# A change to a kernel

A Trainium2 kernel in raw Bass. Each change is traced through the code before it is run; then its result is given, and at the end why.

## The inputs

From the reference program:

~~~python
D_MODEL = 1024
BATCH = 1
SEQ = 256
DEPTH = 2
DEC_BATCH = 1
DEC_SEQ = 256
PAST_LEN = 128
N_EVEN = (DEPTH + 1) // 2
N_ODD = DEPTH // 2
EPS = 1e-6
SSD_HEADS = 16
SSD_HEAD_DIM = 64
SSD_INNER = SSD_HEADS * SSD_HEAD_DIM
SSD_GROUPS = 2
SSD_HPG = SSD_HEADS // SSD_GROUPS
SSD_STATE = 128
SSD_CONV = 3
SSD_CHUNK = 128
SSD_CONV_DIM = SSD_INNER + 2 * SSD_GROUPS * SSD_STATE
MLA_HEADS = 8
MLA_Q_LORA = 256
MLA_KV_LORA = 128
MLA_NOPE = 128
MLA_ROPE = 64
MLA_V = 128
MLA_QBLOCK = 128
ROPE_THETA = 10000.0
EVEN_IN = SSD_INNER + SSD_CONV_DIM + 2 * SSD_HEADS + MLA_Q_LORA + MLA_KV_LORA + MLA_ROPE
EVEN_MIX = SSD_INNER + MLA_HEADS * MLA_V
GLA_HEADS = 4
GLA_KEY = D_MODEL // 2
GLA_VAL = D_MODEL
GLA_HK = GLA_KEY // GLA_HEADS
GLA_HV = GLA_VAL // GLA_HEADS
GLA_GATE_RANK = 16
GLA_GATE_NORM = 16.0
GLA_CHUNK = 64
ODD_IN = 2 * GLA_KEY + 2 * GLA_VAL + 2 * GLA_GATE_RANK
D_FF = 2816
FFN_CONV = 3
kernel_name = 'hybrid_ssd_mla_gla_encoder'
~~~

The reference program's inputs, by name, type and shape:

~~~text
x_prompt: float32 [1, 256, 1024]
x_sample: float32 [1, 256, 1024]
hyb_w_in: float32 [1, 1024, 3040]
ssd_conv_w: float32 [1, 3, 1536]
ssd_conv_b: float32 [1, 1536]
ssd_a_log: float32 [1, 2, 16]
ssd_dt_bias: float32 [1, 2, 16]
ssd_d: float32 [1, 16]
ssd_norm_w: float32 [1, 1024]
mla_q_norm_w: float32 [1, 256]
mla_w_qb: float32 [1, 256, 1536]
mla_kv_norm_w: float32 [1, 128]
mla_w_kvb: float32 [1, 128, 2048]
hyb_w_out: float32 [1, 2048, 1024]
gla_w_in: float32 [1, 1024, 3104]
gla_w_gk2: float32 [1, 2, 16, 512]
gla_b_gk: float32 [1, 2, 512]
gla_norm_w: float32 [1, 256]
gla_w_out: float32 [1, 1024, 1024]
ffn_w_in: float32 [2, 1024, 5632]
ffn_conv_w: float32 [2, 3, 5632]
ffn_conv_b: float32 [2, 5632]
ffn_w_out: float32 [2, 2816, 1024]
norm_w: float32 [2, 4, 1024]
~~~

## The kernel

This version passes the check below. Parts that the changes do not touch are left out, as marked.

~~~python
from contextlib import ExitStack
import concourse.bass as bass
import numpy as np
from concourse import mybir
F32, F32R = mybir.dt.float32, mybir.dt.float32r
ACT, ALU, AX = mybir.ActivationFunctionType, mybir.AluOpType, mybir.AxisListType
P = 128
D = 1024
KD = D // P
SEQ, NREQ = 256, 2
T = SEQ * NREQ
NBLK = T // P
EPS = 1e-6
HEADS, HDIM = 16, 64
GHEADS = 8
QLORA, NOPE, ROPE, MHEADS = 256, 128, 64, 8
QSCALE = float(NOPE + ROPE) ** -0.5
GLA_HEADS, CH = 4, 64
# ... lines 19 to 21 left out
FF = 2816 // P
# ... lines 23 to 25 left out
BASE, BLOCKS, _at = {}, [], 0
for _n, _c, _k in STREAM:
    BASE[_n] = _at
# ... lines 29 to 35 left out
    slot, after, loads, split_at = [], [], [], {}
# ... lines 37 to 52 left out
LATE = {0: (7,), 1: (7,), 2: (6, 7), 3: (7,)}
# ... lines 54 to 56 left out
PAIRS = KD // 2
# ... lines 58 to 66 left out
CCOLS = {"ident": 0, "maskF": 128, "maskB": 512, "rot": 896, "seldup": 1024, "selrot": 1152}
NCONST = 1280
def build_program(nc, x_in, w_stream, w_gk, params, consts, rope, glac, out):
    ctx = ExitStack()
    with ctx:
        sems = {}
        def sem(name):
            if name not in sems:
                sems[name] = ctx.enter_context(nc.semaphore(name))
            return sems[name]
        def sb(name, cols, dtype=F32, stack=ctx, parts=P):
            return stack.enter_context(nc.sbuf_tensor(name, [parts, cols], dtype))
        xres = sb("xres", KD * T)
        raw, wlo, whi = [], [], []
        def slot(i, stack):
            with ExitStack() as s:
# ... lines 83 to 90 left out
        with ExitStack() as s:
            xtok_late = sb("xtok1", NBLK * T, F32, s)
        with ExitStack() as s:
            vp1 = sb("vp1", NBLK * 2 * P, F32, s)
            prob1 = sb("prob1", 4 * SEQ, F32, s)
        with ExitStack() as s:
            kk1 = sb("kk1", NREQ * NCH * SEQ, F32, s)
        cbuf = [sb(f"cbuf{i}", T) for i in range(4)]
        par = sb("par", NPARAM)
        ident = sb("ident", P)
        ones = sb("ones", SEQ)
        small = sb("small", 16)
        with ExitStack() as s:
            xw_hi = sb("xw_hi", KD * T, F32R, s)
            xw_lo = sb("xw_lo", KD * T, F32R, s)
# ... lines 106 to 114 stand in the diff
            gsq = [sb(f"gsq{i}", T, F32, s) for i in range(4)]
            kk3 = sb("kk3", NREQ * NCH * SEQ, F32, s)
            att = [sb(f"att{i}", NREQ * 2 * SEQ, F32, s) for i in range(2)]
        sb("xw_region", 2 * KD * T)
        with ExitStack() as s:
            zbuf = sb("zbuf", KD * T, F32, s)
            mq = sb("mq", 4 * T, F32, s)
            co_hi = sb("co_hi", MHEADS * T, F32R, s)
            co_lo = sb("co_lo", MHEADS * T, F32R, s)
            cosin = sb("cosin", 2 * T, F32, s)
            cst = sb("cst", NCONST - P, F32, s)
# ... lines 126 to 132 stand in the diff
                sqbuf = [sb(f"sqbuf{i}", T, F32, q) for i in range(2)]
            with ExitStack() as q:
                m_hyb = sb("m_hyb", KD * T, F32, q)
            with ExitStack() as q:
# ... lines 137 to 144 left out
                vp0 = sb("vp0", NBLK * 2 * P, F32, q)
# ... lines 146 to 149 left out
        with ExitStack() as s:
            sb("zbuf_mq", 12 * T, F32, s)
            ebuf = [sb(f"ebuf{i}", 3 * T, F32, s) for i in range(2)] + [ebuf2, ebuf3]
            cbm = sb("cbm", 4 * 3 * SEQ, F32, s)
# ... lines 154 to 162 stand in the diff
            sb("to_kk0", 592, F32, s)
            for i in range(SLOTS, MORE_SLOTS):
                slot(i, s)
        with ExitStack() as s:
            sqx_ffn = sb("sqx_ffn", KD * T, F32, s)
        with ExitStack() as s:
            with ExitStack() as q:
# ... lines 170 to 173 left out
            with ExitStack() as q:
                vtok = sb("vtok", NBLK * D, F32, q)
                with ExitStack() as q2:
                    qt2 = sb("qt2", T, F32, q2)
                    ek2 = sb("ek2", T, F32, q2)
                    qt3 = sb("qt3", T, F32, q2)
                    sb("to_gl_slice_4", 2 * T, F32, q2)
                    ek3 = sb("ek3", T, F32, q2)
# ... lines 182 to 184 left out
                gsum = sb("gsum", 4 * NBLK, F32, q)
                with ExitStack() as q2:
                    qx = [sb(f"qx{i}", NREQ * P, F32, q2) for i in range(2)]
                    diag = sb("diag", 4 * P, F32, q2)
                wgk = sb("wgk", 2 * 4 * P, F32, q)
                wsel = sb("wsel", P, F32, q)
                with ExitStack() as q2:
                    qx += [sb(f"qx{i}", NREQ * P, F32, q2) for i in (2, 3)]
# ... lines 193 to 198 left out
            with ExitStack() as q:
                m_gla = sb("m_gla", KD * T, F32, q)
        bank = [ctx.enter_context(nc.psum_tensor(f"bank{i}", [P, T], F32)) for i in range(8)]
# ... lines 202 to 207 left out
        def prm(name, c=0):
            return par[:, bass.ds(PCOLS[name] + c, 1)]
# ... lines 210 to 229 left out
        w_hi, w_lo, mm = sem("w_hi"), sem("w_lo"), sem("mm_block")
# ... lines 231 to 233 left out
        def load(sp, f):
# ... lines 235 to 239 left out
            elif f >= SLOTS:
                sp.wait_ge(mm, AFTER[f] + 1)
# ... lines 242 to 247 left out
        def lo(eng, engine, f):
            s, n = SLOT[f], BLOCKS[f][3] * P
            eng.wait_ge(w_hi, f + 1)
            engine.tensor_tensor(wlo[s][:, 0:n], raw[s][:, 0:n], whi[s][:, 0:n].bitcast(F32),
                                 ALU.subtract).then_inc(w_lo, 1)
# ... lines 253 to 264 left out
        def product(pe, f, out_ap, a_hi, a_lo, kts=None, k0=0, w0=0, start=True, stop=True, by_chunk=None, r=None,
# ... lines 266 to 269 left out
            for k in range(kts):
# ... lines 271 to 277 left out
                if frees_last and k == 0:
                    first.then_inc(mm, 1)
                if beside and done + k + 1 in beside:
                    beside[done + k + 1]()
            if last_of_block:
                last.then_inc(mm, 1)
# ... lines 284 to 329 left out
        def pe_out_sums(pe, k, r):
            pe.wait_ge(sem("out_acc"), of("out_acc", k) + EARLY[k] - 1)
            pe.wait_ge(sem("out_lsq"), of("out_lsq", k) + len(LATE[k]) * (r + 1))
            for b in (2 * r, 2 * r + 1):
                parts = [sqacc] + [cbuf[2 + i] for i in range(len(LATE[k]))]
# ... lines 335 to 342 left out
        def pe_group(pe, k, name, banks):
            base = BASE[name]
            for r in range(NREQ):
                for c in range(KD):
                    pe.wait_ge(sem("res_lo"), of("res_lo", k) + r * KD + c + 1)
                    for j in range(GROUP[k]):
# ... lines 349 to 352 left out
                        if r == 1 and c == KD - 1:
                            last.then_inc(mm, 1)
# ... lines 355 to 367 left out
        def act_out(act, k, m_tile, between=None):
            name, per = OUT[k]
            base = BASE[name]
            for c in range(EARLY[k]):
# ... lines 372 to 379 left out
                nc.scalar.activation(ck(m_tile, c), obank(k, c)[:], ACT.Copy,
                                     scale=prm("norm", m_norm(k) + c)).then_inc(sem("out_m"), 1)
            his(act, base + EARLY[k] * per)
            nc.scalar.activation(small[:, k + 1:k + 2], prm("eps"), ACT.Sqrt)
            def late(r):
                for i, c in enumerate(LATE[k]):
# ... lines 386 to 391 left out
                    nc.scalar.activation(ckr(m_tile, c, r)[:, 0], late_bank(k, c, r), ACT.Copy,
                                         scale=prm("norm", m_norm(k) + c)).then_inc(sem("out_m"), 1)
            def deviation(r):
                act.wait_ge(sem("out_ss"), of("out_ss", k) + r + 1)
                nc.scalar.activation(small[:, 8 + 2 * r:10 + 2 * r], bank[7][:, 2 * r:2 * r + 2], ACT.Sqrt,
                                     bias=prm("eps"), scale=1.0 / D).then_inc(sem("out_sd"), 1)
# ... lines 398 to 409 left out
        def act_res_high(act, k, r, c0, c1):
            for c in range(c0, c1):
                act.wait_ge(sem("res_x"), of("res_x", k) + r * PAIRS + c // 2 + 1)
                nc.scalar.activation(ckr(xw_hi, c, r)[:, 0], ckr(xres, c, r)[:, 0], ACT.Copy,
                                     scale=prm("norm", x_norm(k) + c)).then_inc(sem("res_hi"), 1)
# ... lines 415 to 418 left out
        def act_res_rstd(act, k, at):
            act.wait_ge(sem("res_ss"), of("res_ss", k) + 1)
            nc.scalar.activation(small[:, 12:16], bank[7][:, 4:8], ACT.Sqrt, bias=prm("eps"),
                                 scale=1.0 / D).then_inc(sem("res_sd"), 1)
# ... lines 423 to 450 left out
        def dve_diagonal(dve, cols, to, first, reciprocals, diagonals):
# ... lines 452 to 455 left out
            nc.vector.tensor_tensor(to.rearrange("p (b x) -> p b x", x=P),
                                    small[:, cols].unsqueeze(2).broadcast_to([P, n, P]),
                                    ident[:].unsqueeze(1).broadcast_to([P, n, P]), ALU.mult).then_inc(
                                        sem(diagonals), 1)
        def dve_res(dve, k, m_tile):
# ... lines 461 to 463 left out
            def scale(r, i):
# ... lines 465 to 469 left out
                nc.vector.tensor_tensor(m, m, rstd_of(r).unsqueeze(1).broadcast_to([P, 2, SEQ]),
                                        ALU.mult).then_inc(sem("res_t"), 1)
            def add(r, i):
                dve.wait_ge(sem("res_t"), of("res_t", k) + r * PAIRS + i + 1)
                x = ckr(xres, 2 * i, r, 2)
                nc.vector.tensor_tensor(x, x, ckr(m_tile, 2 * i, r, 2), ALU.add).then_inc(sem("res_x"), 1)
# ... lines 476 to 489 left out
        def dve_res_low(dve, k, r, c):
            dve.wait_ge(sem("res_hi"), of("res_hi", k) + r * KD + c + 1)
            nc.vector.scalar_tensor_tensor(out=ckr(xw_lo, c, r)[:, 0], in0=ckr(xres, c, r)[:, 0],
                                           scalar=prm("norm", x_norm(k) + c), in1=ckr(xw_hi, c, r)[:, 0].bitcast(F32),
                                           op0=ALU.mult, op1=ALU.subtract).then_inc(sem("res_lo"), 1)
        def dve_res_rstd(dve, k, sqx):
            for r in range(NREQ):
                dve.wait_ge(sem("res_sq"), of("res_sq", k) + (r + 1) * PAIRS)
                nc.vector.tensor_reduce(of_request(sqacc, r),
                                        sqx[:].rearrange("p (c r s) -> p r s c", c=KD, r=NREQ)[:, r], AX.X,
                                        ALU.add).then_inc(sem("res_red"), 1)
# ... lines 501 to 503 left out
        def act_start(act):
            hi(act, 0)
            act.wait_ge(sem("par_in"), 16)
            for r in range(NREQ):
                for c in range(KD):
                    if c % 2 == 0:
                        act.wait_ge(sem(f"x_in{r * PAIRS + c // 2}"), 16)
                    nc.scalar.activation(ckr(xw_hi, c, r)[:, 0], ckr(xres, c, r)[:, 0], ACT.Copy,
                                         scale=prm("norm", x_norm(-1) + c)).then_inc(sem("res_hi"), 1)
# ... lines 513 to 531 left out
        def dve_taps(dve, src, dst, w, n, of, center, taps, count):
            dve.wait_ge(sem(center), count + 1)
            nc.vector.scalar_tensor_tensor(out=req(dst[:])[:, :, 1:SEQ], in0=req(src[:])[:, :, 0:SEQ - 1],
                                           scalar=prm(w, of), in1=req(dst[:])[:, :, 1:SEQ], op0=ALU.mult,
                                           op1=ALU.add).then_inc(sem(taps), 1)
            dve.wait_ge(sem(taps), 2 * count + 1)
            nc.vector.scalar_tensor_tensor(out=req(dst[:])[:, :, 0:SEQ - 1], in0=req(src[:])[:, :, 1:SEQ],
                                           scalar=prm(w, of + 2 * n), in1=req(dst[:])[:, :, 0:SEQ - 1], op0=ALU.mult,
                                           op1=ALU.add).then_inc(sem(taps), 1)
# ... lines 541 to 553 left out
        def act_fin(act, l):
            base = BASE[f"fin{l}"]
            for t in range(FF):
                for u in range(2):
# ... lines 558 to 560 left out
                    nc.scalar.activation(cbuf[u][:], ubuf[u][:], ACT.Identity, bias=prm(f"fb{l}", u * FF + t),
                                         scale=prm(f"fw{l}", 2 * FF + u * FF + t)).then_inc(sem("fin_mid"), 1)
# ... lines 563 to 567 left out
                nc.scalar.activation(cbuf[2][:], cbuf[0][:], ACT.Gelu_apprx_tanh).then_inc(sem("fin_gelu"), 1)
# ... lines 569 to 571 left out
                nc.scalar.activation(ck(g_hi, t), cbuf[3][:], ACT.Copy).then_inc(sem("fin_hi"), 1)
        def dve_fin(dve, l):
            base = BASE[f"fin{l}"]
            def low(t):
                dve.wait_ge(sem("fin_hi"), of("fin_hi", l) + t + 1)
                nc.vector.tensor_tensor(ck(g_lo, t), cbuf[3][:], ck(g_hi, t).bitcast(F32), ALU.subtract).then_inc(
                    sem("fin_lo"), 1)
            for t in range(FF):
                for u in range(2):
                    j = 2 * t + u
                    dve.wait_ge(mm, base + j + 1)
# ... lines 583 to 594 left out
                nc.vector.tensor_tensor(cbuf[3][:], cbuf[2][:], cbuf[1][:], ALU.mult).then_inc(
# ... lines 596 to 607 left out
        def pe_hin(pe):
            base = BASE["hin"]
            pe_start(pe, [hbank(j) for j in range(3)])
            def block(j):
                if j == 22:
                    pe.wait_ge(sem("cb_set"), 16)
# ... lines 614 to 626 left out
            for j in range(2 * SIDE, 24):
                block(j)
                if 0 <= j - TURN0 < NBLK:
# ... lines 630 to 636 left out
        def act_hin(act):
            base = BASE["hin"]
            def conv(t, ft):
                for u in range(2):
# ... lines 641 to 644 left out
                    nc.scalar.activation(cbuf[u][:], ubuf[u][:], ACT.Identity, bias=prm("cb", c),
                                         scale=prm("cw", 12 + c)).then_inc(sem("hin_mid"), 1)
                for u in range(2):
# ... lines 648 to 650 left out
                    nc.scalar.activation(ck(xbc, c), cbuf[u][:], ACT.Silu).then_inc(sem("hin_silu"), 1)
# ... lines 652 to 655 left out
                act.wait_ge(sem("hin_u"), j + 1)
                nc.scalar.activation(ck(zbuf, j - 16), ubuf[j % 2][:], ACT.Silu).then_inc(sem("hin_zsilu"), 1)
            his(act, base)
            act_res_rstd(act, -1, base + 1)
            act_dt(act)
            his(act, base + 2)
            his(act, base + 3)
            act_mla_squares(act)
            turns(act, CONV0, SIDE, conv)
            act_mla_deviation(act)
            act.wait_ge(sem("dt_dve"), 9)
            act.dma_start(at_both[64:128, :].bitcast(F32), at_lo[:].bitcast(F32)).then_inc(sem("at_in"), 16)
            turns(act, SIDE, Z0, conv)
            for j in range(2 * Z0, 24):
                gate(j)
                i = j - TURN0
                if 0 <= i < NBLK:
                    act.wait_ge(sem("xs_T"), 2 * i + 1)
                    nc.scalar.activation(xtok[0][:, i * T:(i + 1) * T], bank[4][:],
                                         ACT.Copy).then_inc(sem("xtok_act"), 1)
# ... lines 676 to 678 left out
        def dve_hin(dve):
            base = BASE["hin"]
            for j in range(4):
                dve.wait_ge(mm, base + j + 1)
                scaled(dve, ck(mq, j), hbank(j)).then_inc(sem("hin_u"), 1)
# ... lines 684 to 686 left out
            def conv(t, ft):
                for u in range(2):
                    c = 2 * t + u - 4
                    dve.wait_ge(mm, base + 2 * t + u + 1)
# ... lines 691 to 693 left out
                for u in range(2):
                    c = 2 * t + u - 4
                    dve_taps(dve, ubuf[u], cbuf[u], "cw", 12, c, "hin_mid", "hin_taps", c)
# ... lines 697 to 701 left out
            for j in range(2 * Z0, 24):
                u = j % 2
                dve.wait_ge(mm, base + j + 1)
# ... lines 705 to 707 left out
                    dve.wait_ge(sem("hin_zsilu"), j - 17)
                scaled(dve, ubuf[u][:], hbank(j)).then_inc(sem("hin_u"), 1)
                if j < 2 * Z0 + 2:
                    dve_mla_rstd(dve, u)
# ... lines 712 to 743 stand in the diff
                                 bias=prm("dtb")[0:64]).then_inc(sem("dt_act"), 1)
            act.wait_ge(sem("dt_act"), 1)
            nc.scalar.activation(cbuf[2][0:64, :], cbuf[2][0:64, :], ACT.Exp, scale=-1.0).then_inc(sem("dt_act"), 1)
            nc.scalar.activation(small[0:64, 0:1], prm("alog")[0:64], ACT.Exp).then_inc(sem("dt_act"), 1)
# ... lines 748 to 756 stand in the diff
                ins.then_inc(sem("dt_dve"), 1)
            def done(k):
                dve.wait_ge(sem("dt_dve"), k)
            dve.wait_ge(sem("dt_act"), 4)
            done(1)
            step(nc.vector.tensor_tensor(dt_f, dt_f, cbuf[3][0:64, :], ALU.add))
            done(2)
            step(nc.vector.tensor_scalar(dta_f, dt_f, small[0:64, 0:1], -1.0, ALU.mult, ALU.mult))
            done(3)
            for r in range(NREQ):
                f = slice(r * SEQ, (r + 1) * SEQ)
                step(nc.vector.tensor_tensor_scan(out=a_f[0:32, f], data0=ones[0:32, 0:SEQ], data1=dta_f[0:32, f],
                                                  initial=0.0, op0=ALU.mult, op1=ALU.add))
                step(nc.vector.tensor_tensor_scan(out=a_f[32:64, f][:, ::-1], data0=ones[32:64, 0:SEQ],
                                                  data1=dta_f[32:64, f][:, ::-1],
                                                  initial=0.0, op0=ALU.mult, op1=ALU.add))
            done(7)
# ... lines 774 to 794 stand in the diff
                pe.wait_ge(sem("hin_silu"), 12)
            else:
                pe.wait_ge(sem("xtok_act"), i)
                pe.wait_ge(sem("xtok_dve"), i)
            for half in range(2):
                for c in range(4):
                    last = nc.tensor.transpose(bank[4 + half][:, c * P:(c + 1) * P],
                                               ck(xbc, half * 4 + c)[:, i * P:(i + 1) * P], ident[:])
                last.then_inc(sem("xs_T"), 1)
            g, r = i // 2, i % 2
            if i:
                pe.wait_ge(sem("cb_set"), 4 * i)
# ... lines 807 to 811 left out
                                        ck(xbc, 10 + g)[:, r * SEQ:(r + 1) * SEQ], start=True, stop=True)
            last.then_inc(sem("cb_mm"), 1)
        def dve_x_turn(dve, i):
            g, r = i // 2, i % 2
# ... lines 816 to 824 stand in the diff
                dve_mla_scale(dve)
# ... lines 826 to 846 stand in the diff
        def pool_ssd(pool):
            def add_square(c):
                pool.wait_ge(sem("ssd_sq"), c + 1)
                if c % 4:
                    if c % 4 > 1:
# ... lines 852 to 894 stand in the diff
                                               in1=bank[4 + c % 2][:], op0=ALU.mult, op1=ALU.add).then_inc(
# ... lines 896 to 908 stand in the diff
        def dve_group_rstd(dve, g):
# ... lines 910 to 934 stand in the diff
                if c >= 3:
                    act.wait_ge(sem("ssd_acc"), group_adds(c - 2))
                nc.scalar.activation(group_rstd[c // 4][:] if c % 4 == 0 else sqbuf[c % 2][:], ck(zbuf, c),
# ... lines 938 to 946 stand in the diff
        def act_group_deviation(act):
            for g in range(2):
                act.wait_ge(sem("ssd_ss"), g + 1)
                nc.scalar.activation(group_rstd[g][:], bank[6 + g][:], ACT.Sqrt, bias=prm("eps"),
                                     scale=2.0 / D).then_inc(sem("ssd_sd"), 1)
        def beside(n):
            return () if n == 0 else (KD - 2, KD - 1) if n == MHEADS - 1 else (n - 1,)
        def dve_ssd_norm(dve, c):
            dve.wait_ge(sem("ssd_rs"), c // 4 + 1)
            nc.vector.tensor_tensor(ck(zbuf, c), ck(zbuf, c), group_rstd[c // 4][:], ALU.mult).then_inc(
                sem("ssd_n"), 1)
        def act_ssd_high(act, c):
            act.wait_ge(sem("ssd_n"), c + 1)
            nc.scalar.activation(ck(xw_hi, c), ck(zbuf, c), ACT.Copy, scale=prm("ssdn", c)).then_inc(
                sem("ssd_hi"), 1)
        def dve_ssd_low(dve, c):
            dve.wait_ge(sem("ssd_hi"), c + 1)
            nc.vector.scalar_tensor_tensor(out=ck(xw_lo, c), in0=ck(zbuf, c), scalar=prm("ssdn", c),
                                           in1=ck(xw_hi, c).bitcast(F32), op0=ALU.mult,
                                           op1=ALU.subtract).then_inc(sem("ssd_lo"), 1)
        def pe_spread(pe, n, first=False):
# ... lines 968 to 1000 stand in the diff
                if n + 3 < HEADS:
                    pe_spread(pe, n + 3)
                if n == HEADS - 1:
                    pe_mla_prep(pe)
# ... lines 1005 to 1010 left out
        def act_mla_squares(act):
            act.wait_ge(sem("hin_u"), 4)
            for i in range(3):
# ... lines 1014 to 1020 stand in the diff
                                     scale=1.0 / n).then_inc(sem("mla_sd"), 1)
        def pe_mla_squares(pe):
            pe.wait_ge(sem("mla_sq"), 3)
            sq = [ebuf[1][:, i * T:(i + 1) * T] for i in range(3)]
# ... lines 1025 to 1027 left out
        def dve_mla_rstd(dve, i):
            dve.wait_ge(sem("mla_sd"), i + 1)
            nc.vector.reciprocal(cbuf[2 + i][:], cbuf[2 + i][:]).then_inc(sem("mla_rs"), 1)
        def dve_mla_scale(dve):
            for i in range(3):
                dve.wait_ge(sem("mla_rs"), min(i, 1) + 1)
                nc.vector.tensor_tensor(ck(mq, 1 + i), ck(mq, 1 + i), cbuf[2 + min(i, 1)][:],
                                        ALU.mult).then_inc(sem("mla_n"), 1)
        def act_mla_prep(act):
            act.wait_ge(sem("mla_n"), 3)
            act.wait_ge(sem("ssd_y"), 8)
            for i in range(2):
                nc.scalar.activation(ck(qn_hi, i), ck(mq, 2 + i), ACT.Copy, scale=prm("qn", i)).then_inc(
                    sem("mla_hi"), 1)
            act.wait_ge(sem("ssd_y"), 12)
            nc.scalar.activation(ckv_hi[:], ck(mq, 1), ACT.Copy, scale=prm("kvn")).then_inc(sem("mla_hi"), 1)
        def dve_mla_low(dve):
            for i, (dst, src, w) in enumerate(((ck(qn_lo, 0), ck(qn_hi, 0), prm("qn", 0)),
                                               (ck(qn_lo, 1), ck(qn_hi, 1), prm("qn", 1)),
                                               (ckv_lo[:], ckv_hi[:], prm("kvn")))):
                dve.wait_ge(sem("mla_hi"), i + 1)
# ... lines 1049 to 1056 stand in the diff
            dve.wait_ge(sem("rope_in"), 16)
            dve.wait_ge(sem("mla_kr"), 1)
            for i in range(2):
                nc.vector.tensor_tensor(kr_part[i][:], bank[2 + i][:], cosin[:, i * T:(i + 1) * T],
                                        ALU.mult).then_inc(sem("mla_kd"), 1)
        def dve_mla_prep(dve):
            dve.wait_ge(sem("mla_kd"), 2)
            dve.wait_ge(sem("ssd_y"), 16)
            for u in range(2):
                on = slice(64 * u, 64 * u + 64)
                nc.vector.tensor_tensor(kre[u][on, :], kr_part[0][on, :], kr_part[1][on, :],
                                        ALU.add).then_inc(sem("mla_kd"), 1)
        def pe_mla(pe):
            base = BASE["mla"]
# ... lines 1071 to 1092 left out
            def by_token(i):
# ... lines 1094 to 1123 left out
            def scores(n):
# ... lines 1125 to 1129 left out
                for r in range(NREQ):
                    keys_of = slice(r * SEQ, (r + 1) * SEQ)
                    for qb in range(2):
# ... lines 1133 to 1135 left out
                        if n == 0 and r == 0 and qb == 0:
                            first.then_inc(mm, 1)
# ... lines 1138 to 1151 left out
            def values(n, frees=False):
# ... lines 1153 to 1156 left out
                for r in range(NREQ):
                    pe.wait_ge(sem("mla_pT_dve" if r else "mla_pT_act"), n + 1)
                    for kb in range(2):
# ... lines 1160 to 1163 left out
                        if frees and r == 0 and kb == 0:
                            last.then_inc(mm, 1)
# ... lines 1166 to 1189 left out
        def act_mla(act):
# ... lines 1191 to 1203 left out
            def soft(n):
# ... lines 1205 to 1208 left out
                for i in range(4):
                    nc.scalar.activation(prob[u][:, i * SEQ:(i + 1) * SEQ],
                                         bank[2 + i // 2][:, (i % 2) * SEQ:(i % 2 + 1) * SEQ], ACT.Exp,
                                         bias=stat[:, 16 * u + 4 + i:16 * u + 5 + i], scale=QSCALE,
# ... lines 1213 to 1247 left out
        def dve_mla(dve):
            def rope(i):
# ... lines 1250 to 1256 left out
                nc.vector.tensor_tensor(qr[:], ubuf[0][:], cosin[:, 0:T], ALU.mult).then_inc(sem("mla_qr"), 1)
            def rotated(i):
                dve.wait_ge(sem("mla_g"), 8 * i + 8)
                nc.vector.tensor_tensor(ubuf[1][:], bank[4][:], cosin[:, T:2 * T], ALU.mult).then_inc(sem("mla_qr"), 1)
# ... lines 1261 to 1398 left out
        def dve_carries(dve):
# ... lines 1400 to 1414 left out
            def add(d, to, a, c, x, n=1):
# ... lines 1416 to 1506 left out
        def dve_zero_keys(dve, n):
            d = n % 2
            for c in ((0, 2) if d == 0 else (1, 3)):
                s0 = CH * (c + 1) if d == 0 else CH * (c - 1)
                nc.vector.memset(kks(n)[:, :, c * SEQ + s0:c * SEQ + s0 + CH], 0.0).then_inc(sem("kk_zero"), 1)
        def dve_keys(dve, n):
# ... lines 1513 to 1520 left out
            step = SEQ + CH
# ... lines 1522 to 1532 left out
            for c in range(NCH):
                if cross(d, c):
                    s0, m, j = cross(d, c)
                    to = kks(n)[:, :, c * SEQ + s0 * CH:c * SEQ + (s0 + m) * CH].rearrange(
# ... lines 1537 to 1646 left out
        def act_gla(act):
# ... lines 1648 to 1665 left out
            def deviation(hd):
                act.wait_ge(sem("gla_ss"), hd + 1)
                at = slice(hd * NBLK, (hd + 1) * NBLK)
                nc.scalar.activation(gsum[:, at], bank[7][:, at], ACT.Sqrt, bias=prm("eps"),
                                     scale=1.0 / (2 * P)).then_inc(sem("gla_sd"), 1)
# ... lines 1671 to 1703 left out
        def dve_gla(dve):
            dve.wait_ge(mm, BASE["gin"] + 25)
            def gated(hd):
                dve.wait_ge(sem("gla_spread"), hd + 1)
                for w in range(2):
                    c = 2 * hd + w
                    if hd:
                        dve.wait_ge(sem("gla_fin"), 2 * c - 2)
                    nc.vector.scalar_tensor_tensor(out=ubuf[w][:], in0=ck(gqkv, 8 + c), scalar=prm("glan", w),
                                                   in1=rstd_bank(hd)[:], op0=ALU.mult, op1=ALU.mult).then_inc(
                                                       sem("gla_fin"), 1)
                    dve.wait_ge(sem("gla_fin"), 2 * c + 1)
                    nc.vector.tensor_tensor(ck(gg, c), ck(gg, c), ubuf[w][:], ALU.mult).then_inc(sem("gla_fin"), 1)
# ... lines 1717 to 1777 left out
        def pool_gla(pool):
            def squares(hd):
                pool.wait_ge(sem("gla_osq"), 2 * hd + 2)
                s0, s1 = gsq[2 * (hd % 2)], gsq[2 * (hd % 2) + 1]
# ... lines 1782 to 1893 left out
def _layout(i):
# ... lines 1895 to 1902 left out
    cols = np.concatenate([misc, kv0 + a(P), q0 + a(QLORA), 1024 + a(1536), a(1024)])
    sample["hin"] = _tiles(i["hyb_w_in"][0], cols)
# ... lines 1905 to 1950 left out
def _constants():
# ... lines 1952 to 1958 left out
    src = np.where(half < ROPE // 2, n + ROPE // 2, n - ROPE // 2)
# ... lines 1960 to 1987 left out
~~~

## The check

Each version is built for the chip and then run in the instruction-level simulator with its race detector on. The run must end, and the outputs must be finite and agree with the reference within bounds. A version can fail by a data race, a semaphore race, a deadlock, NaN or inf, wrong values, a read of memory that it has not written, or a refusal by the build. The simulator fills memory that was never written with NaN and refuses most reads of bytes that still belong to an earlier tile.

## Change 1, to the kernel above

~~~diff
--- before.py
+++ after.py
@@ -106,9 +106,6 @@
         with ExitStack() as s:
             m_ffn = sb("m_ffn", KD * T, F32, s)
         with ExitStack() as s:
-            xdt = [None, None] + [sb(f"xdt{p}", 2 * NBLK * P, F32, s) for p in range(2, PAIRS * 2)]
-            ebuf3 = sb("ebuf3", 3 * T, F32, s)
-        with ExitStack() as s:
             kr_part = [sb(f"kr_part{i}", T, F32, s) for i in range(2)]
         with ExitStack() as s:
             sb("to_xw_chunk_4", 4 * T, F32, s)
@@ -126,7 +123,7 @@
             with ExitStack() as q:
                 with ExitStack() as q2:
                     sb("xs_chunks", 8 * T, F32, q2)
-                    xdt[0:2] = [sb(f"xdt{p}", 2 * NBLK * P, F32, q2) for p in range(2)]
+                    ebuf3 = sb("ebuf3", 3 * T, F32, q2)
                 xbc = sb("xbc", 12 * T, F32, q)
                 xtok = [sb("xtok0", NBLK * T, F32, q), xtok_late]
                 ebuf2 = sb("ebuf2", 3 * T, F32, q)
@@ -154,9 +151,7 @@
             at_both = sb("at_both", T, F32R, s)
             at_lo = sb("at_lo", T, F32R, s, 64)
             ident_r = sb("ident_r", 64, F32R, s)
-            sb("to_dtt", 512 - 64, F32, s)
-            dtt = sb("dtt", NBLK * 64, F32, s)
-            acol = sb("acol", NBLK * 64, F32, s)
+            ucol = sb("ucol", NBLK * 64, F32, s)
         with ExitStack() as s:
             g_hi = sb("g_hi", FF * T, F32R, s)
             g_lo = sb("g_lo", FF * T, F32R, s)
@@ -712,32 +707,24 @@
                 if 0 <= j - TURN0 < NBLK:
                     dve_x_turn(dve, j - TURN0)
                 if j == 20:
-                    dve.wait_ge(sem("xtok_act"), NBLK)
-                    dve.wait_ge(sem("dt_dve"), 12)
-                    dve_xdt(dve, 0)
-                    dve_xdt(dve, 1)
+                    dve.wait_ge(sem("cb_set"), 16)
                 if j == 21:
-                    dve_least(dve, 0)
-                    dve_least(dve, 1)
                     dve_mask(dve, 0)
                 if j == 22:
                     dve_mask(dve, 1)
-                    dve_least(dve, 2)
                     dve_mask(dve, 2)
         def pool_hin(pool):
             for at in range(BASE["hin"], BASE["hin"] + 22):
                 los(pool, at)
-            pool.wait_ge(sem("cb_mm"), NBLK)
-            pool.wait_ge(sem("xtok_act"), NBLK)
-            pool.wait_ge(sem("dt_dve"), 12)
-            pool_xdt(pool, 0, 1)
-            pool_xdt(pool, 1, 1)
+            pool.wait_ge(sem("cb_set"), 16)
             pool_mask(pool, 0)
             pool_mask(pool, 1)
             los(pool, BASE["hin"] + 22)
             pool_mask(pool, 2)
         group_rstd = [rstd, sqacc]
         dt_f, dta_f, a_f = (ebuf[0][0:64, i * T:(i + 1) * T] for i in range(3))
+        u_f = dta_f
+        DT_LEAST = 1e-30
         def act_dt(act):
             act.wait_ge(sem("hin_u"), 1)
             nc.scalar.activation(cbuf[2][0:64, :], mq[0:64, 0:T], ACT.Abs,
@@ -748,9 +735,11 @@
             act.wait_ge(sem("dt_act"), 3)
             nc.scalar.activation(cbuf[3][0:64, :], cbuf[2][0:64, :], ACT.Ln,
                                  bias=ones[0:64, 0:1]).then_inc(sem("dt_act"), 1)
+            act.wait_ge(sem("dt_dve"), 2)
+            nc.scalar.activation(cbuf[2][0:64, :], dt_f, ACT.Ln).then_inc(sem("dt_act"), 1)
         def dve_dt_first(dve):
             dve.wait_ge(sem("hin_u"), 1)
-            nc.vector.tensor_scalar(dt_f, mq[0:64, 0:T], prm("dtb")[0:64], 0.0, ALU.add, ALU.max).then_inc(
+            nc.vector.tensor_scalar(dt_f, mq[0:64, 0:T], prm("dtb")[0:64], DT_LEAST, ALU.add, ALU.max).then_inc(
                 sem("dt_dve"), 1)
         def dve_dt(dve):
             def step(ins):
@@ -774,21 +763,16 @@
             step(nc.vector.tensor_copy(at_both[0:64, :], a_f))
             done(8)
             step(nc.vector.tensor_tensor(at_lo[:], a_f, at_both[0:64, :].bitcast(F32), ALU.subtract))
+            dve.wait_ge(sem("dt_act"), 5)
+            step(nc.vector.tensor_tensor(u_f, cbuf[2][0:64, :], a_f, ALU.subtract))
         def dve_dt_by_token(dve):
             dve.wait_ge(sem("dt_T"), 1)
-            by_token = bank[2][:].rearrange("p (b w n) -> p b w n", b=NBLK, w=2)
-            nc.vector.tensor_copy(dtt[:].rearrange("p (b n) -> p b n", b=NBLK), by_token[:, :, 0, :]).then_inc(
-                sem("dt_dve"), 1)
-            acol4 = acol[:].rearrange("p (b n) -> p b n", b=NBLK)
-            nc.vector.tensor_copy(acol4[:, :, 0:32], by_token[:, :, 1, 0:32]).then_inc(sem("dt_dve"), 1)
-            nc.vector.tensor_scalar(acol4[:, :, 32:64], by_token[:, :, 1, 32:64], -1.0, None, ALU.mult).then_inc(
-                sem("dt_dve"), 1)
+            nc.vector.tensor_copy(ucol[:], bank[2][:, 0:NBLK * 64]).then_inc(sem("dt_dve"), 1)
         def pe_dt_turn(pe):
-            pe.wait_ge(sem("dt_dve"), 7)
+            pe.wait_ge(sem("dt_dve"), 10)
             for b in range(NBLK):
-                for w, src in enumerate((dt_f, a_f)):
-                    last = nc.tensor.transpose(bank[2][:, b * P + w * 64:b * P + w * 64 + 64],
-                                               src[:, b * P:(b + 1) * P], ident[0:64, 0:64])
+                last = nc.tensor.transpose(bank[2][:, b * 64:(b + 1) * 64], u_f[:, b * P:(b + 1) * P],
+                                           ident[0:64, 0:64])
             last.then_inc(sem("dt_T"), 1)
         def pe_x_turn(pe, i):
             if i == 0:
@@ -816,9 +800,10 @@
             dve.wait_ge(sem("xs_T"), 2 * i + 2)
             nc.vector.tensor_copy(xtok[1][:, i * T:(i + 1) * T], bank[5][:]).then_inc(sem("xtok_dve"), 1)
             dve.wait_ge(sem("cb_mm"), i + 1)
-            for d, a, b, s0 in ((0, 0, 256, 0), (0, 256, 384, 384), (1, 0, 128, 0), (1, 128, 384, 256)):
-                at = ((g * 2 + d) * 2 + r) * 384
-                nc.vector.tensor_tensor(cbm[:, at + a:at + b], bank[6][:, s0:s0 + b - a],
+            for d, a, b, s0, to in ((0, 0, 256, 0, 128), (0, 256, 384, 384, 640), (1, 0, 128, 0, 0),
+                                    (1, 128, 384, 256, 384)):
+                at = (2 * g + r) * HEAD_COLS + to
+                nc.vector.tensor_tensor(cbm[:, at:at + b - a], bank[6][:, s0:s0 + b - a],
                                         con("maskB" if d else "maskF", 384)[:, a:b],
                                         ALU.mult).then_inc(sem("cb_set"), 1)
             if i == 0:
@@ -826,21 +811,14 @@
             if i == 2:
                 for h in (slice(0, 64), slice(64, 128)):
                     nc.vector.tensor_copy(ident_r[h, :], ident[h, h]).then_inc(sem("ident_r_set"), 1)
-        def xdt_part(engine, d, p):
-            f0 = d * NBLK * P
-            dt = dtt[:].rearrange("p (b n) -> p b n", b=NBLK)[:, :, d * 32 + 2 * p:d * 32 + 2 * p + 2]
-            return engine.tensor_tensor(
-                xdt[p][:, f0:f0 + NBLK * P].rearrange("p (b h e) -> p b h e", b=NBLK, e=HDIM),
-                xtok[p // 4][:].rearrange("p (b q h e) -> p b q h e", b=NBLK, q=4, h=2)[:, :, p % 4],
-                dt.unsqueeze(3).broadcast_to([P, NBLK, 2, HDIM]), ALU.mult)
-        def dve_xdt(dve, p):
-            xdt_part(nc.vector, 0, p).then_inc(sem("xdt_dve"), 1)
-        def pool_xdt(pool, p, d):
-            xdt_part(nc.gpsimd, d, p).then_inc(sem("xdt_pool"), 1)
+        HEAD_COLS = 768
+        TILES = ((0, 0, 0, 128, 256), (0, 1, 128, 640, 128), (1, 0, 0, 0, 128), (1, 1, 0, 384, 256))
+        def by_request(t, at):
+            return t[:, at:at + 2 * HEAD_COLS].rearrange("p (r x) -> p r x", r=NREQ)
         def pool_mask(pool, n):
-            v, at = n % 4, (n // 8) * 3 * T + 768
-            pool.wait_ge(sem("ssd_exp"), 2 * n + 2)
-            nc.gpsimd.tensor_tensor(ebuf[v][:, 768:1536], ebuf[v][:, 768:1536], cbm[:, at:at + 768],
+            pool.wait_ge(sem("ssd_exp"), 8 * n + 8)
+            e = by_request(ebuf[n % 4], 0)[:, :, 256:512]
+            nc.gpsimd.tensor_tensor(e, e, by_request(cbm, (n // 8) * 2 * HEAD_COLS)[:, :, 256:512],
                                     ALU.mult).then_inc(sem("ssd_mb"), 1)
         def group_adds(c):
             return c - c // 4
@@ -852,43 +830,25 @@
                         pool.wait_ge(sem("ssd_acc"), group_adds(c) - 1)
                     acc = group_rstd[c // 4]
                     nc.gpsimd.tensor_tensor(acc[:], acc[:], sqbuf[c % 2][:], ALU.add).then_inc(sem("ssd_acc"), 1)
-            pool.wait_ge(mm, BASE["hin"] + 24)
-            pool_xdt(pool, 2, 1)
-            pool_xdt(pool, 3, 1)
             los(pool, BASE["mla"] - 1)
-            pool.wait_ge(sem("xtok_dve"), NBLK)
-            pool_xdt(pool, 4, 0)
-            pool_xdt(pool, 4, 1)
             for n in range(3, HEADS):
                 pool_mask(pool, n)
-                if n < 9:
-                    pool_xdt(pool, 5 + (n - 3) // 2, (n - 3) % 2)
-                if n % 2 == 0 and n >= 8:
-                    add_square((n - 8) // 2)
-            for c in range(KD - 4, KD):
+                if n % 2 == 0 and n >= 6:
+                    add_square((n - 6) // 2)
+            for c in range(KD - 3, KD):
                 add_square(c)
-        TILES = [[(r, s, a, b, l0) for r in range(NREQ) for s, a, b, l0 in t]
-                 for t in (((0, 0, 256, 0), (1, 256, 384, P)), ((0, 0, 128, 0), (1, 128, 384, 0)))]
         def abank(n, d):
             return bank[2 * (1 - n % 2) + d]
-        def dve_least(dve, n):
-            v = n % 4
-            dve.wait_ge(sem("a_mm"), 2 * n + 2)
-            if n >= 4:
-                dve.wait_ge(sem("y_mm"), n - 3)
-            for r, s, a, b, l0 in TILES[1]:
-                nc.vector.tensor_scalar(ebuf[v][:, 768 + r * 384 + a:768 + r * 384 + b],
-                                        abank(v, 1)[:, r * SEQ + l0:r * SEQ + l0 + b - a],
-                                        acol[:, bass.ds((2 * r + s) * 64 + 32 + n, 1)], 0.0, ALU.add,
-                                        ALU.min).then_inc(sem("ssd_min"), 1)
         def dve_mask(dve, n):
-            v, at = n % 4, (n // 8) * 3 * T
-            dve.wait_ge(sem("ssd_exp"), 2 * n + 1)
-            nc.vector.tensor_tensor(ebuf[v][:, 0:768], ebuf[v][:, 0:768], cbm[:, at:at + 768],
-                                    ALU.mult).then_inc(sem("ssd_m"), 1)
+            for r in range(NREQ):
+                dve.wait_ge(sem("ssd_exp"), 8 * n + 4 * r + 4)
+                e = ebuf[n % 4][:, r * HEAD_COLS:(r + 1) * HEAD_COLS].rearrange("p (s x) -> p s x", s=3)[:, 0::2]
+                at = (2 * (n // 8) + r) * HEAD_COLS
+                m = cbm[:, at:at + HEAD_COLS].rearrange("p (s x) -> p s x", s=3)[:, 0::2]
+                nc.vector.scalar_tensor_tensor(out=e, in0=e, scalar=LARGEST, in1=m, op0=ALU.min,
+                                               op1=ALU.mult).then_inc(sem("ssd_m"), 1)
+        LARGEST = 3e38
         def dve_ssd(dve):
-            dve_xdt(dve, 2)
-            dve_xdt(dve, 3)
             def gated(c):
                 dve.wait_ge(sem("y_mm"), 2 * c + 2)
                 nc.vector.scalar_tensor_tensor(out=ck(xbc, c), in0=ck(xbc, c), scalar=prm("dskip", c),
@@ -896,13 +856,11 @@
                                                    sem("ssd_y"), 1)
                 dve.wait_ge(sem("ssd_y"), 2 * c + 1)
                 nc.vector.tensor_tensor(ck(zbuf, c), ck(zbuf, c), ck(xbc, c), ALU.mult).then_inc(sem("ssd_y"), 1)
-            for n in range(HEADS):
-                if n + 3 < HEADS:
-                    dve_least(dve, n + 3)
-                if 1 <= n < HEADS - 2:
+            for n in range(1, HEADS):
+                if n + 2 < HEADS:
                     dve_mask(dve, n + 2)
-                if n % 2 and n >= 3:
-                    gated((n - 3) // 2)
+                if n % 2 == 0:
+                    gated((n - 2) // 2)
             dve_mla_low(dve)
             dve_mla_rotated(dve)
             gated(KD - 1)
@@ -910,25 +868,17 @@
             dve.wait_ge(sem("ssd_sd"), g + 1)
             nc.vector.reciprocal(group_rstd[g][:], group_rstd[g][:]).then_inc(sem("ssd_rs"), 1)
         def act_exps(act, n):
-            v = n % 4
             act.wait_ge(sem("a_mm"), 2 * n + 2)
             if n == 0:
-                act.wait_ge(sem("dt_dve"), 12)
-            if n == 3:
-                act.wait_ge(mm, BASE["hin"] + 24)
+                act.wait_ge(sem("dt_dve"), 11)
             if n >= 4:
                 act.wait_ge(sem("y_mm"), n - 3)
-            for r, s, a, b, l0 in TILES[0]:
-                nc.scalar.activation(ebuf[v][:, r * 384 + a:r * 384 + b],
-                                     abank(v, 0)[:, r * SEQ + l0:r * SEQ + l0 + b - a], ACT.Relu, scale=-1.0,
-                                     bias=acol[:, bass.ds((2 * r + s) * 64 + n, 1)]).then_inc(
-                                         sem("ssd_rel"), 1)
-            act.wait_ge(sem("ssd_rel"), 4 * n + 4)
-            nc.scalar.activation(ebuf[v][:, 0:768], ebuf[v][:, 0:768], ACT.Exp, scale=-1.0).then_inc(
-                sem("ssd_exp"), 1)
-            act.wait_ge(sem("ssd_min"), 4 * n + 4)
-            nc.scalar.activation(ebuf[v][:, 768:1536], ebuf[v][:, 768:1536], ACT.Exp).then_inc(
-                sem("ssd_exp"), 1)
+            for r in range(NREQ):
+                for d, s, l0, to, w in TILES:
+                    nc.scalar.activation(ebuf[n % 4][:, r * HEAD_COLS + to:r * HEAD_COLS + to + w],
+                                         abank(n, d)[:, r * SEQ + l0:r * SEQ + l0 + w], ACT.Exp,
+                                         bias=ucol[:, bass.ds((2 * r + s) * 64 + 32 * d + n, 1)]).then_inc(
+                                             sem("ssd_exp"), 1)
         def act_ssd(act):
             def square(c):
                 act.wait_ge(sem("ssd_y"), 2 * c + 2)
@@ -938,9 +888,8 @@
                                      ACT.Square).then_inc(sem("ssd_sq"), 1)
             for n in range(3, HEADS):
                 act_exps(act, n)
-                if n % 2 and n >= 7:
-                    square((n - 7) // 2)
-            square(KD - 3)
+                if n % 2 and n >= 5:
+                    square((n - 5) // 2)
             act_mla_prep(act)
             square(KD - 2)
             square(KD - 1)
@@ -968,33 +917,30 @@
             v = n % 2
             if first:
                 pe.wait_ge(sem("ident_r_set"), 2)
-                pe.wait_ge(sem("dt_dve"), 12)
+                pe.wait_ge(sem("dt_dve"), 11)
                 pe.wait_ge(sem("at_in"), 16)
             else:
-                pe.wait_ge(sem("ssd_rel"), 4 * n - 4)
-                pe.wait_ge(sem("ssd_min"), 4 * n - 4)
+                pe.wait_ge(sem("ssd_exp"), 8 * n - 8)
             for d in range(2):
                 pick = ident_r[:, 32 * d + n:32 * d + n + 1].to_broadcast([P, P])
                 nc.tensor.matmul(abank(v, d)[:], pick, at_both[:], start=True, stop=True).then_inc(sem("a_mm"), 1)
         def pe_ssd(pe):
             def y(n):
                 c, u = n // 2, n % 2
-                if u == 0 and c < 4:
-                    pe.wait_ge(sem("xdt_dve"), c + 1)
-                    pe.wait_ge(sem("xdt_pool"), c + 1)
-                elif u == 0:
-                    pe.wait_ge(sem("xdt_pool"), 2 * c - 2)
-                pe.wait_ge(sem("ssd_m"), n + 1)
+                if n == 0:
+                    pe.wait_ge(sem("xtok_act"), NBLK)
+                    pe.wait_ge(sem("xtok_dve"), NBLK)
+                pe.wait_ge(sem("ssd_m"), 2 * n + 2)
                 pe.wait_ge(sem("ssd_mb"), n + 1)
                 if c >= 2 and u == 0:
                     pe.wait_ge(sem("ssd_y"), 2 * c - 3)
                 for r in range(NREQ):
-                    parts = ((0, 0, 0, 0, 256), (1, 1, 0, 128, 384), (0, 1, P, 256, 384), (1, 0, 0, 0, 128))
-                    for i, (d, s, l0, a, b) in enumerate(parts):
-                        at, x_at = (d * 2 + r) * 384, (d * NBLK + 2 * r + s) * P + u * HDIM
+                    for i, (s, l0, at, w) in enumerate(((0, 0, 128, 256), (1, 0, 384, 256), (0, 0, 0, 128),
+                                                        (1, P, 640, 128))):
+                        e_at, x_at = r * HEAD_COLS + at, (2 * r + s) * T + (c % 4) * P + u * HDIM
                         last = nc.tensor.matmul(bank[4 + c % 2][u * HDIM:(u + 1) * HDIM,
-                                                                r * SEQ + l0:r * SEQ + l0 + b - a],
-                                                xdt[c][:, x_at:x_at + HDIM], ebuf[n % 4][:, at + a:at + b],
+                                                                r * SEQ + l0:r * SEQ + l0 + w],
+                                                xtok[c // 4][:, x_at:x_at + HDIM], ebuf[n % 4][:, e_at:e_at + w],
                                                 start=i == 0, stop=i == 3)
                 last.then_inc(sem("y_mm"), 1)
             for n in range(HEADS):
@@ -1014,7 +960,7 @@
                 nc.scalar.activation(ebuf[1][:, i * T:(i + 1) * T], ck(mq, 1 + i), ACT.Square).then_inc(
                     sem("mla_sq"), 1)
         def act_mla_deviation(act):
-            act.wait_ge(sem("dt_dve"), 2)
+            act.wait_ge(sem("dt_dve"), 10)
             for i, n in enumerate((P, QLORA)):
                 act.wait_ge(sem("mla_ss"), i + 1)
                 nc.scalar.activation(cbuf[2 + i][:], bank[6 + i][:], ACT.Sqrt, bias=prm("eps"),
@@ -1049,8 +995,7 @@
                 nc.vector.scalar_tensor_tensor(out=dst, in0=ck(mq, 1 + (i + 1) % 3), scalar=w, in1=src.bitcast(F32),
                                                op0=ALU.mult, op1=ALU.subtract).then_inc(sem("mla_lo"), 1)
         def pe_mla_prep(pe):
-            pe.wait_ge(sem("ssd_rel"), 4 * HEADS - 4)
-            pe.wait_ge(sem("ssd_min"), 4 * HEADS - 4)
+            pe.wait_ge(sem("ssd_exp"), 8 * HEADS - 8)
             nc.tensor.matmul(bank[2][:], con("seldup"), ck(mq, 0), start=True, stop=True)
             nc.tensor.matmul(bank[3][:], con("selrot"), ck(mq, 0), start=True, stop=True).then_inc(sem("mla_kr"), 1)
         def dve_mla_rotated(dve):
~~~

### Trace

1. Hunks in order.
 - The `xdt` tiles go; `ebuf3` (3T) moves from the xw region to 8T..11T of the `xbc` region.
 - `dtt`, `acol` and the pad go; `ucol` (256 columns) follows `ident_r`.
 - `dve_hin` and `pool_hin`: xdt and least calls go; waits on `cb_set` 16 come.
 - dt chain: `DT_LEAST`, an extra `Ln`, `u_f` over `dta_f`, bank 2 turned as 4 x 64 columns.
 - `cbm` and `ebuf` are laid out per request, 768 columns; masks are recut, with a `min` on DVE.
 - `act_exps` becomes eight `Exp` per head with bias `ucol`; `ssd_rel` and `ssd_min` go.
 - `y` reads `xtok` directly; the `gated`, `square` and `add_square` schedules shift; `act_mla_deviation` waits for `dt_dve` 10.

2. dt counts. `dve_dt_first` gives 1, the add 2, dta 3, four scans 7, `at_both` 8, `at_lo` 9, `u_f` 10, `ucol` 11. ACT: Abs, Exp, Exp, Ln give 4; the new Ln, after `act.wait_ge(sem("dt_dve"), 2)`, gives 5. DVE needs `dt_act` 4 for its add and 5 only for `u_f`, so the two chains interleave without a cycle. The call site of `dve_dt` is left out, but ACT's new wait delays `his(act, base + 2)`; whether an early hin block needs that call cannot be read from the printed lines. All printed waits for 12 became 11 or left.

3. Does `u_f` overwrite something live? It replaces `dta_f`, whose last readers are the scans; `done(7)` covers them. It reads `a_f` (7) and `cbuf[2]` (`dt_act` 5). The next writer of `cbuf[2]` is `act_mla_deviation`, raised from 2 to 10, exactly past that read. `ebuf[0]` is overwritten by `act_exps(0)` only after `dt_dve` 11, hence after the PE turn of `u_f`.

4. Bank 2: transposes write columns 0..255 after `dt_dve` 10; `ucol` copies 256 columns after `dt_T`. `pe_spread(0)` rewrites bank 2 after 11. Index `(2r+s)*64 + 32d + n` matches block b = 2r+s and row 32d+n.

5. Placement of `ucol`: 12T + 6T + 6T + T + T + 64 gives 26T+64..26T+320, inside `co_lo` (20T..28T), in head 6's chunk where `ident_r` already sat. `co_lo` is an MLA result; ucol's last read is `act_exps(15)`, on which the last `y` depends. The `co_lo` writes themselves are left out.

6. `ebuf3` over xbc chunks 8..10, which hold B and C inputs of the cb matmuls. `act_exps(3)` first waits `a_mm` 8, raised by `pe_spread(3)`, issued after all cb matmuls. The Trainium skill's TensorE page states that matmuls start and complete in program order, so those reads are over. The removed wait on `BASE["hin"] + 24` guarded the old place in the xw region. `gated` uses chunks 0..7 only.

7. Layout of a request: (d1,s0) 0..127, (d0,s0) 128..383, (d1,s1) 384..639, (d0,s1) 640..767. `cbm` writes use to = 128, 640, 0, 384 with bank 6 offsets 0, 384, 0, 256: the same tiles. Largest column: 3*768 + 768 = 3072, the size of `cbm`. Pool takes 256..511: forward with l in block 1, s in block 0, and backward with l in block 0, s in block 1. Both are wholly unmasked, with non-positive differences. DVE takes 0..255 and 512..767, the triangles. The columns are disjoint.

8. Overflow: in a triangle's masked half, a_l − a_s is positive and `Exp` may give +inf in `ebuf`. Is it consumed unclamped? No: `op0=ALU.min` with 3e38 comes before the multiply by a `cbm` entry that is zero there, giving 0, not inf*0. Pool has no clamp and meets no such half. PE waits `ssd_m` 2n+2. An inf could still exist inside `ebuf` before the mask; whether the inputs reach exponent 88 is not printed, and the outcome depends on whether the check objects to an intermediate inf.
 `Ln` gets at least 1e-30, so no −inf.

9. Exp/mask/spread counts. `ssd_exp` is 8 per head. DVE waits 8n+4r+4: head 0 at 4 and 8, head 15 at 124 and 128, two `ssd_m` each. Pool waits 8n+8. `pe_spread(n)` waits 8n−8: n=2 needs head 0, the previous reader of the same banks; n=15 needs head 13. `act_exps(n)`, n≥4, waits `y_mm` n−3, so `y(n-4)` is finished with the slot.

10. `y`: head 0 waits for `xtok_act` 4 and `xtok_dve` 4, replacing the xdt waits and also covering the copies out of banks 4 and 5. Address (2r+s)*512 + (c%4)*128 + 64u selects token block, chunk and head. The four matmuls cover 256, 256, 128 and 128 columns, the first with `start` over all 256. Request 1's start clears request 0's bits only after that group is complete. The sum equals the old one with dt inside the exponent.

11. `xtok` now lives until `y(15)`. `xtok1` seems to alias `cbuf`, `vp1` and `prob1`. Printed steps during the heads write no `cbuf`: `act_mla_prep` and `dve_mla_low` write qn/ckv, and `kr_part` lies in the xw region. Soft and value results need MLA matmuls behind `y` on PE. Any early set-up of `vp1` would be in left-out lines.

12. Schedule. DVE n=2: mask 4, then `gated(0)` waiting `y_mm` 2; `y(1)` needs mask 1 only. DVE n=13: mask 15 needs `y_mm` 12; `y(10)` needs `ssd_y` 7, given at n=8. ACT n=15: `square(5)` needs `ssd_y` 12 from DVE n=12 and `ssd_acc` 3 from Pool n=12. Pool n=14: `add_square(4)` needs ACT's square at n=13. Tail: squares 6 and 7, adds 5 to 7. No cycle. `sqbuf` reuse still goes through `group_adds(c - 2)`.

13. `dve.wait_ge(sem("cb_set"), 16)` at j==20: this needs `dve_x_turn(3)` earlier on DVE. The call precedes it in the same iteration, so TURN0 ≤ 17 suffices; TURN0 is not printed. gate starts at 16, so 16 or 17 is natural, and the old wait for `xtok_act` 4 at j==20 fits.

14. Operands: Pool multiplies SBUF only; DVE's `scalar_tensor_tensor` reads SBUF operands of shape [128,2,256]; ACT takes a [128,1] bias and PSUM input. Allocations only shrink or move inside held regions.

15. Weighing: no printed line breaks an order, count or address. The riskiest new access is `ebuf3` over xbc, closed by `a_mm` 8 after the cb matmuls. The residual doubts are a transient inf in `ebuf` before the clamp, then the unseen TURN0. A pass is expected.

Verdict before the run: it passes the check (chance of passing: 69 in 100).

### Result

The version produced NaN or inf.

~~~text
NonfiniteError: dt.float32@bank2_set:[[512, 128], [1, 256]]_acted has 399 nonfinite elements, 1.2176513671875%
~~~

## Trying a fix

Step 8 names it: the message's `bank2_set` view, 128 by 256, is the forward s-block-0 tile of an even head in `act_exps`; 399 of its 32768 `Exp` results are nonfinite. A repair must bound the exponent in all four triangles before `Exp`; the later `min` is too late.

~~~diff
--- before.py
+++ after.py
@@ -710,7 +710,10 @@
                     dve.wait_ge(sem("cb_set"), 16)
                 if j == 21:
+                    dve_least(dve, 0)
+                    dve_least(dve, 1)
                     dve_mask(dve, 0)
                 if j == 22:
                     dve_mask(dve, 1)
+                    dve_least(dve, 2)
                     dve_mask(dve, 2)
         def pool_hin(pool):
@@ -813,9 +816,12 @@
                     nc.vector.tensor_copy(ident_r[h, :], ident[h, h]).then_inc(sem("ident_r_set"), 1)
         HEAD_COLS = 768
-        TILES = ((0, 0, 0, 128, 256), (0, 1, 128, 640, 128), (1, 0, 0, 0, 128), (1, 1, 0, 384, 256))
+        TRIANGLES = ((1, 0, 0, 0), (0, 0, 0, 128), (1, 1, P, 512), (0, 1, P, 640))
+        TILES = ((0, 0, P, 256), (1, 1, 0, 384))
+        def triangles(t, at):
+            return t[:, at:at + HEAD_COLS].rearrange("p (s x) -> p s x", s=3)[:, 0::2]
         def by_request(t, at):
             return t[:, at:at + 2 * HEAD_COLS].rearrange("p (r x) -> p r x", r=NREQ)
         def pool_mask(pool, n):
-            pool.wait_ge(sem("ssd_exp"), 8 * n + 8)
+            pool.wait_ge(sem("ssd_exp"), 6 * n + 6)
             e = by_request(ebuf[n % 4], 0)[:, :, 256:512]
             nc.gpsimd.tensor_tensor(e, e, by_request(cbm, (n // 8) * 2 * HEAD_COLS)[:, :, 256:512],
@@ -840,13 +846,21 @@
         def abank(n, d):
             return bank[2 * (1 - n % 2) + d]
+        EXP_MOST = 64.0
+        def dve_least(dve, n):
+            dve.wait_ge(sem("a_mm"), 2 * n + 2)
+            if n >= 4:
+                dve.wait_ge(sem("y_mm"), n - 3)
+            for r in range(NREQ):
+                for d, s, l0, to in TRIANGLES:
+                    nc.vector.tensor_scalar(ebuf[n % 4][:, r * HEAD_COLS + to:r * HEAD_COLS + to + P],
+                                            abank(n, d)[:, r * SEQ + l0:r * SEQ + l0 + P],
+                                            ucol[:, bass.ds((2 * r + s) * 64 + 32 * d + n, 1)], EXP_MOST, ALU.add,
+                                            ALU.min).then_inc(sem("ssd_min"), 1)
         def dve_mask(dve, n):
             for r in range(NREQ):
-                dve.wait_ge(sem("ssd_exp"), 8 * n + 4 * r + 4)
-                e = ebuf[n % 4][:, r * HEAD_COLS:(r + 1) * HEAD_COLS].rearrange("p (s x) -> p s x", s=3)[:, 0::2]
-                at = (2 * (n // 8) + r) * HEAD_COLS
-                m = cbm[:, at:at + HEAD_COLS].rearrange("p (s x) -> p s x", s=3)[:, 0::2]
-                nc.vector.scalar_tensor_tensor(out=e, in0=e, scalar=LARGEST, in1=m, op0=ALU.min,
-                                               op1=ALU.mult).then_inc(sem("ssd_m"), 1)
-        LARGEST = 3e38
+                dve.wait_ge(sem("ssd_exp"), 6 * n + 3 * r + 3)
+                e = triangles(ebuf[n % 4], r * HEAD_COLS)
+                nc.vector.tensor_tensor(e, e, triangles(cbm, (2 * (n // 8) + r) * HEAD_COLS),
+                                        ALU.mult).then_inc(sem("ssd_m"), 1)
         def dve_ssd(dve):
             def gated(c):
@@ -857,8 +871,10 @@
                 dve.wait_ge(sem("ssd_y"), 2 * c + 1)
                 nc.vector.tensor_tensor(ck(zbuf, c), ck(zbuf, c), ck(xbc, c), ALU.mult).then_inc(sem("ssd_y"), 1)
-            for n in range(1, HEADS):
-                if n + 2 < HEADS:
+            for n in range(HEADS):
+                if n + 3 < HEADS:
+                    dve_least(dve, n + 3)
+                if 1 <= n < HEADS - 2:
                     dve_mask(dve, n + 2)
-                if n % 2 == 0:
+                if n and n % 2 == 0:
                     gated((n - 2) // 2)
             dve_mla_low(dve)
@@ -874,10 +890,13 @@
             if n >= 4:
                 act.wait_ge(sem("y_mm"), n - 3)
+            act.wait_ge(sem("ssd_min"), 8 * n + 8)
             for r in range(NREQ):
-                for d, s, l0, to, w in TILES:
-                    nc.scalar.activation(ebuf[n % 4][:, r * HEAD_COLS + to:r * HEAD_COLS + to + w],
-                                         abank(n, d)[:, r * SEQ + l0:r * SEQ + l0 + w], ACT.Exp,
+                for d, s, l0, to in TILES:
+                    nc.scalar.activation(ebuf[n % 4][:, r * HEAD_COLS + to:r * HEAD_COLS + to + P],
+                                         abank(n, d)[:, r * SEQ + l0:r * SEQ + l0 + P], ACT.Exp,
                                          bias=ucol[:, bass.ds((2 * r + s) * 64 + 32 * d + n, 1)]).then_inc(
                                              sem("ssd_exp"), 1)
+                e = triangles(ebuf[n % 4], r * HEAD_COLS)
+                nc.scalar.activation(e, e, ACT.Exp).then_inc(sem("ssd_exp"), 1)
         def act_ssd(act):
             def square(c):
@@ -921,5 +940,5 @@
                 pe.wait_ge(sem("at_in"), 16)
             else:
-                pe.wait_ge(sem("ssd_exp"), 8 * n - 8)
+                pe.wait_ge(sem("ssd_exp"), 6 * n - 6)
             for d in range(2):
                 pick = ident_r[:, 32 * d + n:32 * d + n + 1].to_broadcast([P, P])
@@ -996,5 +1015,5 @@
                                                op0=ALU.mult, op1=ALU.subtract).then_inc(sem("mla_lo"), 1)
         def pe_mla_prep(pe):
-            pe.wait_ge(sem("ssd_exp"), 8 * HEADS - 8)
+            pe.wait_ge(sem("ssd_exp"), 6 * HEADS - 6)
             nc.tensor.matmul(bank[2][:], con("seldup"), ck(mq, 0), start=True, stop=True)
             nc.tensor.matmul(bank[3][:], con("selrot"), ck(mq, 0), start=True, stop=True).then_inc(sem("mla_kr"), 1)
~~~

Triangle exponents stay at or below 64, so `Exp` is finite and the zero mask clears them; the Pool columns have non-positive differences. `ssd_min` counts 8 per head and `ssd_exp` now 6. `dve_least` stands where the original kernel had it, so no cycle is expected. ACT reads the banks after DVE. The risks are a miscount, an early user of an `ebuf` slot, or a later fault such as `xtok1` sharing space. Chance of passing: 77 in 100.

The patched version passed the check.

The run confirms that bounding the triangles before `Exp` clears the failure under this check; the patched version was not run on a chip. The patch cures the fault. It gives up the direct `Exp` from PSUM for the triangles, and ACT's other bank reads also wait for `ssd_min` 8n+8. No run tested the removal of the `LARGEST` clamp alone, or the bound 64 against another.

## Why change 1 failed

The deciding rule is the check's: an activation's result (`_acted` in the message) must be finite, so a later clamp does not excuse an inf. Before the change, `ACT.Relu` and the `ALU.min` with 0.0 in `dve_least` held the exponent at or below zero. On a chip the clamp and a zero `cbm` would, by the code's arithmetic, turn +inf into 0, so likely only the checker objects (not run). The Trainium skill's ScalarE page gives exp(+Inf) = +Inf for an infinite input; what a finite overflowing exponent gives on a chip was not run.

The trace in hindsight. Step 8 reached the place and left it open: "An inf could still exist inside `ebuf` before the mask". It had tested only whether the inf is consumed unclamped, and step 15 ranked it as a residual doubt. The check lists "NaN or inf" as a failure of its own, beside the demand that the outputs be finite, so a later clamp could not close the step.

The printed removals gave the rest. Step 1 listed the least calls, `ssd_rel` and `ssd_min` as gone, and no step asked what they guarded. A clamp named `LARGEST = 3e38` placed after `Exp` showed that overflow was expected. The input magnitudes are not printed, so certainty was out of reach, but a failure by inf deserved the first rank.

To carry over. When a change drops a bound applied before an `Exp` and clamps the result afterwards, check the range of the exponent over masked elements too. This check rejects an inf that an activation makes at that activation.
